# A change to a kernel

A Trainium2 kernel in raw Bass. Each change is traced through the code before it is run; then its result is given, and at the end why.

## The inputs

From the reference program:

~~~python
D_MODEL = 2048
BATCH = 1
SEQ = 256
DEPTH = 1
D_MIX = D_MODEL
HG_DK = 128
HG_DV = 128
HG_WIDTH = D_MIX // 2
HG_HEADS = HG_WIDTH // HG_DV
HG_QK = HG_HEADS * HG_DK
GDN_DK = 128
GDN_DV = 128
GDN_WIDTH = D_MIX - HG_WIDTH
GDN_HEADS = GDN_WIDTH // GDN_DV
GDN_QK = GDN_HEADS * GDN_DK
CONV_K = 4
CHUNK = 64
D_FF = 4 * D_MODEL
N_MOD = 6
EPS = 1e-6
HG_COLS = 2 * HG_QK + 2 * HG_WIDTH
GDN_CONV_CH = 2 * GDN_QK + GDN_WIDTH
GDN_COLS = GDN_CONV_CH + GDN_WIDTH + 2 * GDN_HEADS
IN_COLS = HG_COLS + GDN_COLS
HEAD_DIM = 64
Q_BLOCK = 128
RMS_EPS = 1e-6
MASK_VALUE = -1e30
ALIBI_MAX_EXP = 8.0
FOX_HEADS = 7
NSA_HEADS = 8
NSA_KV_GROUPS = 2
NSA_CMP_LEN = 32
NSA_CMP_STRIDE = 16
NSA_SEL_BLOCK = 64
NSA_TOP_N = 16
NSA_WINDOW = 512
NSA_FORCE_SCORE = 1e4
DIL_CONFIGS = ((128, 1), (512, 4), (2048, 16))
DIL_HEADS_PER_GROUP = 3
DIL_HEADS = DIL_HEADS_PER_GROUP * len(DIL_CONFIGS)
DIFF_HEADS = 4
DIFF_QK_DIM = 64
DIFF_V_DIM = 2 * DIFF_QK_DIM
NSA_KV = NSA_KV_GROUPS * HEAD_DIM
def setup_inputs(seed=0):
    out = dict(first_inputs(seed))
    for name, value in second_inputs(seed + 1).items():
        if name != "x":
            out[name + "_2"] = value
    return out
def setup_inputs(seed=0):
    import zlib
    import numpy as np
    out = dict(_drawn_inputs(seed))
    spreads = {}
    factors = {'post_mix_norm': 3.46,
     'pre_ffn_norm': 3.545,
     'post_ffn_norm': 3.823,
     'hg_norm': 4.441,
     'gdn_norm': 5.573,
     'ada_b_2': 2.953,
     'norm_mix_g_2': 8.0,
     'norm_ffn_g_2': 8.0,
     'fox_f_bias_2': 40.287,
     'nsa_cmp_pos_2': 7.829,
     'diff_lambda_2': 6.421,
     'diff_subln_g_2': 49.244,
     'final_norm_g_2': 21.22}
    for name, (base, spread) in spreads.items():
        noise = np.random.default_rng([zlib.crc32(name.encode()), seed]).standard_normal(out[name].shape)
        drawn = base * np.exp(spread * noise) if base else spread * noise
        out[name] = __import__('jax').numpy.asarray(drawn.astype(out[name].dtype))
    for name, factor in factors.items():
        out[name] = (out[name] * factor).astype(out[name].dtype)
    return out
~~~

## The kernel

This version passes the check below. Parts that the changes do not touch are left out, as marked.

~~~python
from contextlib import ExitStack
import numpy as np
import concourse.bass as bass
from concourse import mybir
ALU = mybir.AluOpType
ACT = mybir.ActivationFunctionType
AX = mybir.AxisListType
F32 = mybir.dt.float32
F32R = mybir.dt.float32r
I32 = mybir.dt.int32
P = 128
SEQ = 256
TT = SEQ // P
D = 2048
KT = D // P
# ... lines 16 to 21 left out
CW = 512
NT = CW // P
# ... lines 24 to 41 left out
        self.sem, self.n = sem, 0
# ... lines 43 to 106 left out
AK = 2
# ... lines 108 to 110 left out
AGROUPS = KT // AK
ADA_BANK = 7
def ada_column(which, chunk):
    return NMOD * which + NT * chunk
def add_bias(nc, core, which, chunk, chunks, bank=ADA_BANK):
    at, n = NT * chunk, NT * chunks
    bias = (C_BADA, C_BADA2)[which] + at
    sums = ada_column(which, chunk)
    return nc.vector.tensor_tensor(core.mod[:, which, at:at + n], core.ps[:, bank, sums:sums + n],
                                   core.cols[:, bias:bias + n], ALU.add)
# ... lines 121 to 125 left out
        ins = nc.tensor.matmul(core.ps[FOLD * g:FOLD * (g + 1), bank, column:column + NT * chunks], core.fold[:],
                               parts[:, :, g], start=True, stop=True, skip_group_check=True)
    return ins
class Ada:
    def __init__(self, ctx, nc, core, parts, turns, slots=ASLOTS, ring=None, acc=None, folded=True, rows=None):
        self.slots, self.landed, self.folded = slots, core.ada_landed[slots], folded
        self.nc, self.core, self.turns = nc, core, turns
# ... lines 133 to 153 left out
        _, which, chunk0, stride = self.parts[c]
# ... lines 155 to 157 left out
        w, _, chunk0, stride = self.parts[q // AGROUPS]
# ... lines 159 to 169 left out
        for load in range(self.slots, self.turns * n):
# ... lines 171 to 175 left out
        nc, core, n = self.nc, self.core, self.per_turn
        c, k = s // KT, s % KT
        which = self.parts[c][1]
# ... lines 179 to 211 left out
        nc, core = self.nc, self.core
        _, which, chunk0, stride = self.parts[c]
# ... lines 214 to 223 left out
        nc, core, chunks = self.nc, self.core, self.turns * self.per_turn
        pe.wait_ge(core.ada_sums_ready, self.chunks0 + chunks)
        for which, first, n, at in self.groups:
# ... lines 227 to 234 left out
        for _, which, chunk0, stride in self.parts:
# ... lines 236 to 244 left out
        kt = KG * kg + k
# ... lines 246 to 269 left out
        ins = nc.scalar.activation(core.hT[:, k, :], core.hT[:, k, :], ACT.Identity, bias=core.mod[:, 0, k:k + 1])
    return ins
SUMS_SETUP = 0
def phase_setup(nc, core, t, ada):
# ... lines 274 to 277 left out
    sq_ready, sums_ready, root_ready = core.norm_sems
    with ExitStack() as ctx:
        x_in, vec_in, c_in, small_in, ones_done, ident_done, vec_t, c_t, x_t, x_free, made = (
            ctx.enter_context(nc.semaphore(n)) for n in
# ... lines 282 to 284 left out
        block = ctx.enter_context(nc.Block())
        @block.sync
        def _(sp):
            rows = lambda a, r: a.rearrange("l n -> (l n)").rearrange("(r p) -> r p", p=P)
            sp.dma_start(c_rows[0:KT], rows(t["c"], KT)).then_inc(c_in, 16)
            sp.dma_start(c_rows[KT:2 * KT], rows(t["c_2"], KT)).then_inc(c_in, 16)
            sp.dma_start(x_rows, t["x"][0].rearrange("(t p) f -> p t f", p=P)).then_inc(x_in, 16)
            for n in range(4):
                ada.load(sp, 0, n)
            prefetch(sp, core, pe_stream)
            for n in range(4, FIRST_ASLOTS):
                ada.load(sp, 0, n)
            loads, groups = len(DVE_CHUNKS) * AGROUPS, pe_stream.groups
            rest = loads - FIRST_ASLOTS - LAST_LOADS
            for g in range(RING, groups):
                refill(sp, core, pe_stream, g // pe_stream.unit, g % pe_stream.unit)
                at = g - RING
                for n in range(rest * at // (groups - RING), rest * (at + 1) // (groups - RING)):
                    ada.load_when_free(sp, 0, FIRST_ASLOTS + n)
            prefetch(sp, core, core.streams["in_1"])
            for n in range(loads - LAST_LOADS, loads):
                ada.load_when_free(sp, 0, n)
        @block.gpsimd
        def _(pool):
            nc.gpsimd.memset(core.ident[:], 0.0).then_inc(core.pool.sem, 1)
            core.pool.n += 1
            pool.wait_ge(core.pool.sem, core.pool.n)
            nc.gpsimd.affine_select(out=core.ident[:], in_=core.ident[:], compare_op=ALU.not_equal, fill=1.0,
                                    base=0, pattern=[[-1, P]], channel_multiplier=1).then_inc(ident_done, 1)
            nc.gpsimd.memset(core.ones[:], 1.0).then_inc(ones_done, 1)
            pool.wait_ge(ones_done, 1)
            core.pool.link(pool, nc.gpsimd.memset(core.eps[:], EPS))
            core.pool.link(pool, nc.gpsimd.memset(core.one[:], 1.0))
            core.eps_made = core.pool.n
            core.pool.link(pool, nc.gpsimd.memset(core.fold[:], 0.0))
            for g in range(P // FOLD):
                core.pool.link(pool, nc.gpsimd.affine_select(
                    out=core.fold[:], in_=core.fold[:], compare_op=ALU.not_equal, fill=1.0, base=-FOLD * g,
                    pattern=[[-1, FOLD]], channel_multiplier=1))
            for n in range(len(LEVELS)):
                level_mask(nc, core, pool, core.up_mask, 0, n)
            core.pool.link(pool, nc.gpsimd.memset(core.pick[:], 0.0))
            core.pool.link(pool, nc.gpsimd.affine_select(
                out=core.pick[:], in_=core.pick[:], compare_op=ALU.not_equal, fill=1.0, base=0,
                pattern=[[-1, HH], [0, P]], channel_multiplier=1))
# ... lines 330 to 460 left out
    for _ in range(products):
        nc.tensor.matmul(core.ps[:, WARM_BANK, 0:P], core.ident[:], core.ones[:], start=True, stop=True)
def sum_tiles(nc, core, pe, bank, squares, tiles):
    for k in tiles:
        ins = nc.tensor.matmul(core.ps[:, bank, 0:SEQ], core.ones[:], squares(k), start=(k == 0), stop=(k == KT - 1),
                               skip_group_check=True)
# ... lines 467 to 469 left out
        self.nc, self.core, self.link, self.squares, self.ready = nc, core, link, squares, ready
# ... lines 471 to 479 left out
        for to, first, n in additions:
# ... lines 481 to 489 left out
        self.nc, self.core, self.link = nc, core, link
# ... lines 491 to 522 left out
    def __init__(self, nc, core, link, at, square_points, sum_points, gained=None, points=None, sum_point=None):
        self.nc, self.core, self.link, self.at, self.gained = nc, core, link, at, gained
# ... lines 525 to 568 left out
    def __init__(self, nc, core, link, gain, which, shift, scale, x_squares, y_squares=None, y=None, y_gain=None,
                 y_gate=None, last_y=None):
        self.nc, self.core, self.link, self.last_y = nc, core, link, last_y
        self.gain, self.which, self.shift, self.scale = gain, which, shift, scale
# ... lines 573 to 604 left out
        nc, core, v = self.nc, self.core, self.core.dve
# ... lines 606 to 617 left out
        nc, core, link, hT = self.nc, self.core, self.link, self.core.hT
# ... lines 619 to 655 left out
        self.nc, self.core, self.c = nc, core, c
# ... lines 657 to 686 left out
        nc, core = self.nc, self.core
# ... lines 688 to 751 left out
def phase_split_product(nc, core, name, following, last_step, evictions=None, ada=None, ada_turns=None, entry=None,
# ... lines 753 to 768 left out
    with ExitStack() as ctx:
# ... lines 770 to 777 left out
        block = ctx.enter_context(nc.Block())
# ... lines 779 to 818 left out
        def _(sp):
            load_rest(sp, core, st)
            if following:
                prefetch(sp, core, core.streams[following])
# ... lines 823 to 977 left out
        def _(pe):
# ... lines 979 to 986 left out
            def group(i, q):
# ... lines 988 to 992 left out
                for n, (ks, nts) in enumerate(batches):
# ... lines 994 to 1010 left out
                    for k in ks:
# ... lines 1012 to 1014 left out
                        for nt in nts:
                            ins = nc.tensor.matmul(rest(nt) if two else acc(c, nt), w[:, held, 1, nt * P:(nt + 1) * P],
                                                   x[:, kt, 0, :], start=False, stop=(kt == KT - 1),
                                                   skip_group_check=True)
# ... lines 1019 to 1022 left out
            def turn(i):
                for q in range(st.unit):
# ... lines 1025 to 1031 left out
                    for k in range(KG):
# ... lines 1033 to 1048 left out
                        for nt in range(NT):
                            nc.tensor.matmul(accs[nt], w[:, held, 0, cols[nt]], xk[:, 1, :], start=False, stop=False,
                                             skip_group_check=True)
# ... lines 1052 to 1069 left out
        if ada:
            @block.gpsimd
            def _(pool):
                if ring is not None:
                    pool.wait_ge(core.x_low, KT * (x0 + 1))
                ada.first_loads(pool)
                ada.other_loads(pool)
# ... lines 1077 to 1083 left out
class Banks:
    COUNT = 6
    def __init__(self, ctx, nc, uses):
# ... lines 1087 to 1092 left out
        self.filled = ctx.enter_context(nc.semaphore("bank_filled"))
# ... lines 1094 to 1097 left out
        before = self.at[name] - self.COUNT
# ... lines 1099 to 1103 left out
class Ring:
    def __init__(self, ctx, nc, name, banks):
        self.banks, self.order, self.at = banks, [], {}
        self.claimed, self.released = {"act": 0, "dve": 0}, {"act": 0, "dve": 0}
        self.filled = ctx.enter_context(nc.semaphore(f"{name}_filled"))
        self.emptied = {e: ctx.enter_context(nc.semaphore(f"{name}_emptied_{e}")) for e in self.claimed}
    def claim(self, pe, name, engine):
        before = len(self.order) - len(self.banks)
# ... lines 1112 to 1129 left out
class Pace:
# ... lines 1131 to 1134 left out
            yield
    def at(self, slot):
# ... lines 1137 to 1145 stand in the diff
LEVEL_SLOT, LEVEL_SLOTS, TURN_STEP_SLOT = 78, 15, 4
ADA_SUM_SLOT, TURN_SUM_SLOT, GATE_SLOT = 28, 18, 28
def phase_in_1(nc, core, w_ada, w_in):
    st = core.streams["in_1"]
    big, ps, hT = core.big, core.ps, core.hT
# ... lines 1151 to 1163 left out
    steps = ("sig_ready", "f_ready", "lf_ready", "k_ready", "scanned", "diff_ready", "exp_ready", "prod_ready",
             "sq_ready", "rs_ready", "silu_ready", "convolved", "conv_act", "qk_squared", "qk_rooted", "z_ready", "softplus", "gates_in",
# ... lines 1166 to 1170 left out
    with ExitStack() as ctx:
        s = {n: ctx.enter_context(nc.semaphore(n)) for n in steps}
        for_heads = Ring(ctx, nc, "hgrn_bank", (4, 5, 6))
        ring = flat(GG, HH).rearrange("p (s k n) -> p s k n", s=IN_1_ASLOTS, k=AK)
        x = ctx.enter_context(nc.sbuf_tensor("in_1_h_parts", [P, KT, 2, SEQ], F32R))
        w = ctx.enter_context(nc.sbuf_tensor("in_1_weight_parts", [P, KG, 2, CW], F32R))
        X = ctx.enter_context(nc.sbuf_tensor("scaled", [P, 2, HH * SEQ], F32))
        A = ctx.enter_context(nc.sbuf_tensor("attn_t", [P, HH, 3, P], F32))
        turn_ada = Ada(ctx, nc, core, [(w_ada, 0, TURN_CHUNK, 1)], 1, ASLOTS,
                       X[:].rearrange("p a b -> p (a b)").rearrange("p (s k n) -> p s k n", s=ASLOTS, k=AK),
                       A[:, 0:HH, :, :].rearrange("p h c t -> p (h c t)")[:, 0:2 * CW].rearrange(
                           "p (c z n) -> p c z n", c=1, z=2), folded=False)
        ada = Ada(ctx, nc, core, [(w_ada, 0, 2 * NT, 1)], LAST, IN_1_ASLOTS, ring,
# ... lines 1184 to 1188 left out
        block = ctx.enter_context(nc.Block())
# ... lines 1190 to 1194 left out
        @block.sync
        def _(sp):
            for g in range(RING, st.groups):
                i, q = g // st.unit, g % st.unit
                refill(sp, core, st, i, q)
                for n in AFTER_REFILL.get(q, ()):
                    if 1 <= i + n // st.unit < st.turns:
                        ada.load_when_free(sp, i - 1 + n // st.unit, n % st.unit)
            prefetch(sp, core, core.streams["out_1"])
        @block.tensor
        def _(pe):
            def gates():
# ... lines 1207 to 1209 left out
                for n in range(KT):
                    yield from pace.until(GATE_SLOT + n)
                    ins = nc.tensor.matmul(ps[0:2 * HH, bank, 0:SEQ], core.w_gates[:, n, :], hT[:, n, :],
                                           start=(n == 0), stop=(n == KT - 1), skip_group_check=True)
# ... lines 1214 to 1217 left out
                nc.tensor.matmul(ps[0:HH, bank, 0:SEQ], core.ident[0:2 * HH, HH:2 * HH], both_gates, start=True,
                                 stop=True, skip_group_check=True).then_inc(for_heads.filled, 1)
# ... lines 1220 to 1231 left out
            def level(l):
                for n in range(2 if l == 0 else 4):
# ... lines 1234 to 1237 left out
                    for j in range(4):
# ... lines 1239 to 1243 left out
                        ins = nc.tensor.matmul(ps[:, bank, j * P:(j + 1) * P], X[:, l % 2, k_at:k_at + P],
                                               X[:, l % 2, q_at:q_at + P], start=True, stop=True,
                                               skip_group_check=True)
# ... lines 1247 to 1258 left out
            def outputs():
                for n in range(4):
# ... lines 1261 to 1265 left out
                    for j in range(2):
# ... lines 1267 to 1270 left out
                        nc.tensor.matmul(out[:, P:SEQ], v0, A[:, h, 2, :], start=True, stop=False,
                                         skip_group_check=True)
                        ins = nc.tensor.matmul(out[:, P:SEQ], v1, A[:, h, 1, :], start=False, stop=True,
                                               skip_group_check=True)
                    ins.then_inc(for_heads.filled, 1)
            def mean_squares():
                for n in range(4):
                    yield from pace.until(mean_slot + 2 * n)
                    pe.wait_ge(s["sq_ready"], n + 1)
                    bank = for_heads.claim(pe, ("ss", n), "act")
                    nc.tensor.matmul(ps[:, bank, :], core.ones[:], X[:, 0, 512 * n:512 * n + 512], start=True,
                                     stop=True, skip_group_check=True).then_inc(for_heads.filled, 1)
            def key_squares():
                for n in range(8):
# ... lines 1285 to 1287 left out
                    nc.tensor.matmul(ps[:, bank, :], core.ones[:], rooted(n // 4)[:, 512 * (n % 4):512 * (n % 4) + 512],
                                     start=True, stop=True, skip_group_check=True).then_inc(for_heads.filled, 1)
# ... lines 1290 to 1321 left out
        def _(pool):
            tapped = core.rs
            turn_ada.first_loads(pool)
            turn_ada.other_loads(pool)
            pool.wait_ge(core.x_low, KT * (x0 + 1))
            pool.wait_ge(for_heads.emptied["act"], for_heads.release_of("gates"))
            for part, first in ((0, 0), (1, 0), (2, HH)):
                if part == 1:
                    pool.wait_ge(s["conv_act"], 1)
                if part == 2:
                    pool.wait_ge(s["diff_ready"], NL)
                evicted(pool, GQ + part * HH)
                for j in range(HH):
                    src, to = big[:, GQ + part * HH + j, :], hT[:, first + j, :]
                    weight = lambda tap: core.cols[:, C_CONV + tap * 3 * HH + part * HH + j:
                                                   C_CONV + tap * 3 * HH + part * HH + j + 1]
                    nc.gpsimd.tensor_scalar(to, src, weight(3), None, ALU.mult)
                    for tap in (2, 1, 0):
                        back = 3 - tap
                        core.pool.link(pool, nc.gpsimd.tensor_scalar(tapped[:, back:SEQ], src[:, 0:SEQ - back],
                                                                     weight(tap), None, ALU.mult))
                        ins = nc.gpsimd.tensor_tensor(to[:, back:SEQ], to[:, back:SEQ], tapped[:, back:SEQ], ALU.add)
                        core.pool.link(pool, ins)
                pool.sem_inc(s["convolved"], 1)
        @block.scalar
        def _(act):
# ... lines 1348 to 1426 left out
            def roots():
# ... lines 1428 to 1434 left out
                nc.scalar.activation(X[:, 1, :], X[:, 1, :], ACT.Exp, scale=-0.5).then_inc(s["rs_ready"], 1)
# ... lines 1436 to 1465 left out
        def _(dve):
            v = core.dve
            def last_factors():
# ... lines 1469 to 1473 left out
                dve.wait_ge(v.sem, v.n)
                v.link(dve, input_factors(nc, core, 8, KT))
            def last_shift():
                dve.wait_ge(core.ada_sums_taken, turn_ada.chunks0 + 2)
                add_bias(nc, core, 0, TURN_CHUNK, 1).then_inc(s["last_shift"], 1)
# ... lines 1479 to 1551 left out
            def gated():
                o, silu = hT[:, 0:HH, :].rearrange("p a b -> p (a b)"), flat(HG, HH)
                for m in range(2):
                    yield from pace.until(mean_slot + 17 + m)
                    half = slice(m * 1024, (m + 1) * 1024)
                    if m == 0:
                        dve.wait_ge(s["rs_ready"], 1)
# ... lines 1559 to 1575 left out
                for m in range(2):
                    yield from pace.until(mean_slot + 25 + m)
                    half = slice(m * 1024, (m + 1) * 1024)
                    if m == 0:
                        dve.wait_ge(s["silu_ready"], 1)
                        dve.wait_ge(v.sem, scaled)
# ... lines 1582 to 1628 left out
def phase_gdn(nc, core, w_ada):
    big, ps = core.big, core.ps
# ... lines 1631 to 1634 left out
    NI = len(inv_levels)
# ... lines 1636 to 1642 left out
    for l in range(NI):
# ... lines 1644 to 1649 left out
    with ExitStack() as ctx:
        banks = Banks(ctx, nc, uses)
        n_act = {name: banks.order[banks.at[name]][1] for name, e in uses if e == "act"}
        n_dve = {name: banks.order[banks.at[name]][1] for name, e in uses if e == "dve"}
# ... lines 1654 to 1662 stand in the diff
        gates = core.gates[:].rearrange("p (a t) -> p a t", a=2)
        pc = ctx.enter_context(nc.sbuf_tensor("gdn_token_cols", [P, 8, HH], F32))
# ... lines 1665 to 1676 left out
        ada = Ada(ctx, nc, core, [(w_ada, 0, chunk, 1) for chunk in GDN_CHUNKS], 1)
        block = ctx.enter_context(nc.Block())
        quad = lambda a, n: a[:, 4 * n:4 * n + 4, :]
        quad_ps = lambda name: ps[:, banks.bank(name), :].rearrange("p (n t) -> p n t", t=P)
        half_ps = lambda name, n: quad(ps[:, banks.bank(name), :].rearrange("p (n t) -> p n t", t=HP), n)
        EDGES = (slice(0, HP), slice(HP, P))
# ... lines 1683 to 1688 stand in the diff
                                    base=0, pattern=[[1, P]], channel_multiplier=-1)
            core.pool.link(pool, nc.gpsimd.affine_select(out=strict[:], in_=core.ones[:], compare_op=ALU.is_gt,
                                                         fill=0.0, base=0, pattern=[[1, P]], channel_multiplier=-1))
            made["strict"] = core.pool.n
            ada.first_loads(pool)
            for edge in EDGES:
                core.pool.link(pool, nc.gpsimd.tensor_copy(up_square[edge, 1:, :], core.up_mask[edge, 1:, edge]))
            for n in reversed(range(1, len(LEVELS))):
                level_mask(nc, core, pool, low_mask, 1, n)
                for edge in EDGES:
                    core.pool.link(pool, nc.gpsimd.tensor_copy(low_square[edge, n, :], low_mask[edge, n, edge]))
                made[n] = core.pool.n
                if n == len(LEVELS) - 1:
                    nc.gpsimd.memset(U[LOW, :, TOP], 0.0).then_inc(cleared, 1)
                    pool.wait_ge(cleared, 1)
                if n in (4, 2):
                    for load in range(4 + (4 - n), 6 + (4 - n)):
                        ada.load_when_free(pool, 0, load)
            for load in range(8, len(GDN_CHUNKS) * AGROUPS):
                ada.load_when_free(pool, 0, load)
        @block.scalar
        def _(act):
# ... lines 1711 to 1736 left out
                    ins = nc.scalar.activation(KTOK[:, 4 * n + j, :], quad_ps(("kt", n))[:, j, :], ACT.Copy,
                                               scale=pc[:, 5, 4 * n + j:4 * n + j + 1])
                ins.then_inc(banks.emptied["act"], 1)
            for l in range(NI):
                for n in range(4):
                    banks.wait_filled(act, ("p", l, n))
                    rows_of = LOW if l == NI - 1 else slice(0, P)
# ... lines 1744 to 1751 left out
                if l == 0:
                    nc.scalar.activation(GB, GB, ACT.Exp).then_inc(eg_bc, 1)
# ... lines 1754 to 1761 left out
            for n in range(4):
                banks.wait_filled(act, ("o", n))
                pso = ps[:, banks.bank(("o", n)), :]
                nc.scalar.activation(BB[:, 512 * n:512 * n + 512], pso, ACT.Square).then_inc(sq_ready, 1)
# ... lines 1766 to 1769 left out
            act.wait_ge(a.sem, a.n)
            for n in range(4):
                nc.scalar.activation(GB[:, 512 * n:512 * n + 512], GB[:, 512 * n:512 * n + 512], ACT.Exp, scale=-0.5
                                     ).then_inc(rs_ready, 1)
        @block.tensor
        def _(pe):
# ... lines 1776 to 1802 left out
            fill_products("kk", k_all, 0, 2)
            fill_rows(4, HH)
            fill_products("kk", k_all, 2, 4)
# ... lines 1806 to 1811 stand in the diff
                    fill(("nt", n), [(half_ps(("nt", n), 0)[e, j, :], NTb[e, m, e], core.ident[e, e], True, True)
                                     for j, m in in_quad(n) for e in EDGES])
# ... lines 1814 to 1817 left out
            for l in range(NI):
                for n in range(4):
# ... lines 1820 to 1824 left out
                    if l < NI - 1:
                        fill(("p", l, n), [(p[e, j, :], NTb[e, m, e], T[e, m, :], True, True)
                                           for j, m in in_quad(n) for e in EDGES])
# ... lines 1828 to 1833 stand in the diff
                    if l < NI - 1:
                        fill(("d", l, n), [(d[e, j, :], UD[e, m, :], P1[e, m, :], True, True)
# ... lines 1836 to 1841 stand in the diff
                if l == 0:
                    fill_products("qk", q_all, 0, 4)
            pe.wait_ge(r0_ready, 2 * HH)
            for n in range(2):
                pe.wait_ge(banks.emptied["dve"], n_dve[("d", NI - 1, 2 * n + 1)])
# ... lines 1847 to 1856 left out
            for n in range(2):
                pe.wait_ge(r1_ready, n + 1)
                fill(("vn1", n), [(quad_ps(("vn1", n))[:, j, :], U[:, 2 * (4 * n + j) + 1, :],
                                   value(1, 4 * n + j), True, True) for j in range(4)])
            pe.wait_ge(qd_ready, 1)
            pe.wait_ge(qkm_ready, 1)
# ... lines 1863 to 1873 left out
            for n in range(4):
                pe.wait_ge(sq_ready, n + 1)
                fill(("ss", n), [(ps[:, banks.bank(("ss", n)), :], core.ones[:], BB[:, 512 * n:512 * n + 512],
# ... lines 1877 to 1879 left out
        @block.vector
        def _(dve):
            v = core.dve
            half_of = lambda a, half: a[:, half * 1024:(half + 1) * 1024]
            NTb, BBb = as_blocks(NT_), as_blocks(BB)
# ... lines 1885 to 1901 left out
            def strict_products(half, masked):
# ... lines 1903 to 1905 left out
                dve.wait_ge(v.sem, masked)
                for n in range(2 * half, 2 * half + 2):
                    dve.wait_ge(banks.emptied["dve"], n_dve[("kk", n)])
                    nc.vector.tensor_tensor(quad(NTb, n), quad(NTb, n), quad(BBb, n), ALU.mult).then_inc(nt_ready, 1)
# ... lines 1910 to 1925 left out
            dve.wait_ge(core.pool.sem, made["strict"])
# ... lines 1927 to 1932 left out
            dve.wait_ge(v.sem, identities)
            dve.wait_ge(core.pool.sem, made[len(LEVELS) - 1])
# ... lines 1935 to 1950 left out
            for l, L in enumerate(inv_levels[:-1]):
                m = LEVELS.index(L)
                dve.wait_ge(core.pool.sem, made[m])
                for n in range(4):
# ... lines 1955 to 1960 left out
                    sum_steps(LEVEL_STEPS[l])
# ... lines 1962 to 1964 left out
                if l == 1:
                    dve.wait_ge(banks.emptied["dve"], n_dve[("qk", 3)])
                    nc.vector.tensor_tensor(as_blocks(QK), as_blocks(QK), bcast(incl[:], 2 * HH), ALU.mult
                                            ).then_inc(qkm_ready, 1)
                if l == 2:
                    dve.wait_ge(eg_bc, 1)
                    nc.vector.tensor_tensor(QD, big[:, GQ:GQ + HH, P:SEQ],
                                            GB.rearrange("p (h t) -> p h t", t=SEQ)[:, :, P:SEQ], ALU.mult
                                            ).then_inc(qd_ready, 1)
            dve.wait_ge(cleared, 1)
            for n in range(4):
                dve.wait_ge(banks.emptied["dve"], n_dve[("d", NI - 2, n)])
                for edge in EDGES:
                    nc.vector.tensor_copy(quad(U, n)[edge, :, edge], quad(UD, n)[edge])
            for n in range(4):
                banks.wait_filled(dve, ("d", NI - 1, n))
                nc.vector.tensor_copy(quad(U, n)[TOP, :, LOW], half_ps(("d", NI - 1, n), 1)[TOP]
                                      ).then_inc(banks.emptied["dve"], 1)
            sum_steps(STEPS_BEFORE_KEYS)
            dve.wait_ge(r0_ready, 2 * HH)
            for n in range(2):
# ... lines 1986 to 1993 left out
                dve.sem_inc(r1_ready, 1)
            sum_steps(STEPS_BEFORE_OUTPUTS)
# ... lines 1996 to 1998 left out
            for n, at in enumerate(quarters):
                dve.wait_ge(sq_ready, n + 1)
# ... lines 2001 to 2003 left out
            sum_steps(KT * len(GDN_CHUNKS) - done)
            for n, at in enumerate(quarters):
                dve.wait_ge(banks.emptied["dve"], n_dve[("o", n)])
                dve.wait_ge(rs_ready, n + 1)
# ... lines 2008 to 2013 stand in the diff
        gate_ready, gate_used = (ctx.enter_context(nc.semaphore(n)) for n in ("gate_ready", "gate_used"))
        nc.vector.sem_inc(gate_used, NT)
# ... lines 2016 to 2020 left out
class ColumnSquares(XSquares):
    def sum(self, pe, tiles):
        for k in tiles:
            for t in range(TT):
                ins = self.nc.tensor.matmul(self.core.ps[:, SUMS_COLUMNS, t:t + 1],
                                            self.squares(k)[:, t * P:(t + 1) * P], self.core.ones[:, 0:1],
                                            start=(k == 0 and t == 0), stop=(k == KT - 1 and t == TT - 1),
                                            skip_group_check=True)
# ... lines 2029 to 2034 left out
def phase_write_out(nc, core, link, x_squares, out):
# ... lines 2036 to 2039 left out
    with ExitStack() as ctx:
# ... lines 2041 to 2043 left out
        block = ctx.enter_context(nc.Block())
# ... lines 2045 to 2050 left out
        @block.tensor
        def _(pe):
            for n in range(NB - 2):
                turn(pe, n)
            pe.wait_ge(link.x_squared, link.adds + 8)
            x_squares.sum(pe, range(12, 16)).then_inc(link.x_summed, 1)
            for n in range(NB - 2, NB):
                pe.wait_ge(gained, 1)
                if n == NB - 1:
                    pe.wait_ge(link.root, link.roots + 1)
                turn(pe, n)
# ... lines 2062 to 2064 left out
        @block.scalar
        def _(act):
            x_squares.square(6)
            act.wait_ge(link.x_summed, link.sums + 1)
            nc.scalar.activation(rs[:], core.ps[:, SUMS_COLUMNS, 0:TT], ACT.Sqrt, bias=core.eps[:], scale=1.0 / D
                                 ).then_inc(link.root, 1)
            act.wait_ge(link.x_scaled, link.tiles + 1)
            for n in range(0, NB, 2):
                act.wait_ge(turned, n + 1)
                dst, src, scale = block_of(n)
                nc.scalar.activation(dst, src, ACT.Copy, scale=scale).then_inc(copied_act, 1)
        @block.vector
        def _(dve):
            for k in range(12, 16):
                ins = nc.vector.tensor_scalar(core.hT[:, k, :], core.xT[:, k, :],
                                              core.cols[:, C_FINAL + k:C_FINAL + k + 1], None, ALU.mult)
            ins.then_inc(gained, 1)
            dve.wait_ge(link.root, link.roots + 1)
            nc.vector.reciprocal(rs[:], rs[:]).then_inc(link.x_scaled, 1)
            dve.wait_ge(link.x_scaled, link.tiles + 1)
            for n in range(1, NB, 2):
                dve.wait_ge(turned, n + 1)
                dst, src, scale = block_of(n)
                nc.vector.tensor_scalar(dst, src, scale, None, ALU.mult).then_inc(copied_dve, 1)
        @block.sync
        def _(sp):
            rows = out[0].rearrange("(t p) f -> p t f", p=P)
            for n in range(4):
                t, f = n % 2, 1024 * (n // 2)
                if t == 0:
                    sp.wait_ge(copied_act, 2 * (n // 2) + 2)
                else:
                    sp.wait_ge(copied_dve, 2 * (n // 2) + 2)
                sp.dma_start(rows[:, t, f:f + 1024], y[:, t, f:f + 1024]).then_inc(stored, 16)
            sp.wait_ge(stored, 64)
# ... lines 2100 to 2148 left out
        at, width, _ = IN_2[2 * i + q // 4]
# ... lines 2150 to 2187 left out
MOD_CHUNK, MOD_CHUNKS, MOD_SLOT, MOD_SLOTS, MOD_RING = 12, 8, 56, 20, 4
MOD_STEPS, MOD_SUM = 13, 14
def phase_mixer(nc, core, entry, mix, t, w_ada_2):
    st = core.streams["in_2"]
    g0, x0 = core.split_groups, core.split_phases
    big, ps, tok = core.big, core.ps, tokens(core)
# ... lines 2194 to 2206 left out
    with ExitStack() as ctx:
# ... lines 2208 to 2228 left out
        mod_ring = spare[:, 0:8, :].rearrange("p a b -> p (a b)").rearrange("p (s n) -> p s n", s=MOD_RING)
        mod_acc = spare[:, 8:12, :].rearrange("p a b -> p (a b)").rearrange("p (s n) -> p s n", s=2)
        mod_landed = [ctx.enter_context(nc.semaphore(f"mod_landed_{n}")) for n in range(MOD_RING)]
# ... lines 2232 to 2235 left out
        block = ctx.enter_context(nc.Block())
        @block.sync
        def _(sp):
            for g in range(RING, st.groups):
                refill(sp, core, st, g // TURN, g % TURN)
            prefetch(sp, core, core.streams["out_2"])
        @block.tensor
        def _(pe):
# ... lines 2244 to 2297 left out
            def modulation():
                yield from pace.until(MOD_SLOT + MOD_SLOTS * (MOD_CHUNKS - 1) + MOD_SUM)
                bank = for_turned.claim(pe, "modulation", "dve")
                pe.wait_ge(s["mod_summed"], MOD_CHUNKS)
                fold_rows(nc, core, bank, 0, mod_rows[:]).then_inc(for_turned.filled, 1)
# ... lines 2303 to 2317 left out
            def pack(n):
                start = PACK_SLOTS[n]
                kind, maps, _, _ = packs[n]
                for m in range(0, len(maps), 2):
# ... lines 2322 to 2326 left out
                    for c, (a, b) in enumerate(halves):
                        for out, (qt, kt, half, (table, _)) in zip(outs, two):
                            rows = slice(half * HD, (half + 1) * HD)
                            ins = nc.tensor.matmul(out[:, a:b], big[rows, qt, c * P:(c + 1) * P], big[rows, kt, 0:b - a],
                                                   start=(c == 0), stop=(table != "fox" and c == 1),
                                                   skip_group_check=True)
                            if c and table != "fox":
                                ins.then_inc(for_scores.filled, 1)
                    for out, (_, _, _, (table, h)) in zip(outs, two):
                        if table == "fox":
                            nc.tensor.matmul(out[:, 0:PAIRED], core.pick[0:FOX, h, :], fox_row, start=False, stop=True,
                                             skip_group_check=True).then_inc(for_scores.filled, 1)
# ... lines 2339 to 2348 left out
                for u, pair in enumerate(pairs[n]):
# ... lines 2350 to 2356 left out
                    for y, (row, width, terms) in enumerate(pair):
# ... lines 2358 to 2368 left out
                        for z, (a, b, lhsT, rhs) in enumerate(parts):
                            ins = nc.tensor.matmul(ps[0:height, bank, y * SEQ + a:y * SEQ + b], lhsT, rhs,
                                                   start=(z == 0), stop=(z == len(parts) - 1),
                                                   skip_group_check=True)
# ... lines 2373 to 2376 left out
            for c, banks in enumerate(chunks):
                chunk_width = IN_2[c][1]
                for kt in range(KT):
# ... lines 2380 to 2386 left out
                    for u, units in enumerate(banks):
# ... lines 2388 to 2390 left out
                        for j, ((kind, at, width, *_), part, col, n) in enumerate(units):
# ... lines 2392 to 2397 left out
                            for i, (a, b) in enumerate(((1, 0), (0, 1), (0, 0))):
                                ins = nc.tensor.matmul(out, stationary[:, a], moving[:, b],
                                                       start=(kt == 0 and i == 0 and j == 0),
                                                       stop=(kt == KT - 1 and i == 2 and j == len(units) - 1),
                                                       skip_group_check=True)
# ... lines 2403 to 2543 left out
        def _(pool):
            nc.gpsimd.iota(disti[:, 0:P], [[-1, P]], base=0, channel_multiplier=1)
            nc.gpsimd.iota(disti[:, P:PAIRED], [[-1, SEQ]], base=P, channel_multiplier=1)
            nc.gpsimd.iota(cmpi, [[P, TT], [-16, N_CMP]], base=-31, channel_multiplier=1).then_inc(s["iota_done"], 1)
            core.pool.link(pool, nc.gpsimd.memset(far, FAR))
            nc.gpsimd.memset(blk, 0.0)
            nc.gpsimd.memset(mix.VC[:], 0.0).then_inc(s["masks_ready"], 1)
            pool.wait_ge(s["dist_f"], 1)
            for n in range(4):
                for c, (lo, hi) in enumerate(halves):
                    nc.gpsimd.affine_select(out=mix.dist[:, n, lo:hi], in_=mix.dist[:, n, lo:hi], compare_op=ALU.is_ge,
                                            fill=FAR, base=P * c, pattern=[[-1, hi - lo]], channel_multiplier=1)
            nc.gpsimd.affine_select(out=mix.valid_cmp[:], in_=mix.dist_cmp[:], compare_op=ALU.is_ge, fill=FAR,
                                    base=-31, pattern=[[P, TT], [-16, N_CMP]], channel_multiplier=1
                                    ).then_inc(s["causal_done"], 1)
            pool.wait_ge(s["causal_done"], 1)
            nc.gpsimd.affine_select(out=mix.dist[:, 1, P:PAIRED], in_=mix.dist[:, 1, P:PAIRED], compare_op=ALU.is_ge,
                                    fill=FAR, base=0, pattern=[[1, SEQ]], channel_multiplier=-1
                                    ).then_inc(s["causal_done"], 1)
            for_scores.wait_filled(pool, "hidden")
            v = w_ada_2.rearrange("(k p) n -> p k n", p=P)
            for step in range(KT * MOD_CHUNKS):
                n, k = step // KT, step % KT
                if step >= MOD_RING:
                    pool.wait_ge(s["mod_steps"], step - MOD_RING + 1)
                pool.dma_start(mod_ring[:, step % MOD_RING, :], v[:, k, (MOD_CHUNK + n) * CW:(MOD_CHUNK + n + 1) * CW]
                               ).then_inc(mod_landed[step % MOD_RING], 16)
        @block.vector
        def _(dve):
# ... lines 2573 to 2651 left out
            def modulation(n):
                for k in range(KT):
                    yield from pace.until(MOD_SLOT + MOD_SLOTS * n + MOD_STEPS * k // KT)
                    step = KT * n + k
                    number = core.c_act[:, KT + k:KT + k + 1]
                    if k == 0 and n:
                        dve.wait_ge(s["mod_summed"], n)
                    dve.wait_ge(mod_landed[step % MOD_RING], 16 * (step // MOD_RING + 1))
                    if k < 2:
                        nc.vector.tensor_scalar(mod_acc[:, k, :], mod_ring[:, step % MOD_RING, :], number, None, ALU.mult
                                                ).then_inc(s["mod_steps"], 1)
                    else:
                        dve.wait_ge(s["mod_steps"], step - 1)
                        nc.vector.scalar_tensor_tensor(
                            out=mod_acc[:, k % 2, :], in0=mod_ring[:, step % MOD_RING, :], scalar=number,
                            in1=mod_acc[:, k % 2, :], op0=ALU.mult, op1=ALU.add).then_inc(s["mod_steps"], 1)
                dve.wait_ge(s["mod_steps"], KT * (n + 1))
                v.link(dve, nc.vector.tensor_tensor(mod_acc[:, 0, :], mod_acc[:, 0, :], mod_acc[:, 1, :], ALU.add))
                v.link(dve, nc.vector.transpose(mod_acc[:, 1, :], mod_acc[:, 0, :]))
                nc.vector.tensor_reduce(mod_rows[:, n, :], mod_acc[:, 1, :].rearrange("p (b j) -> p b j", j=FOLD), AX.X,
                                        ALU.add).then_inc(s["mod_summed"], 1)
                if n < MOD_CHUNKS - 1:
                    return
                yield from pace.until(MOD_SLOT + MOD_SLOTS * n + MOD_SUM + 4)
                bank, at, end = for_turned.wait_filled(dve, "modulation"), NT * MOD_CHUNK, NT * (MOD_CHUNK + MOD_CHUNKS)
                nc.vector.tensor_tensor(core.mod[:, 1, at:end], ps[:, bank, 0:end - at],
                                        core.cols[:, C_BADA2 + at:C_BADA2 + end], ALU.add
                                        ).then_inc(for_turned.releases("dve", "modulation"), 1)
# ... lines 2680 to 2781 left out
class LateHeads:
    BANK = 5
    def __init__(self, nc, core, squared, summed, root, scaled, squares_at, roots_at):
        self.nc, self.core = nc, core
# ... lines 2786 to 2791 left out
    def sums(self, pe):
        pe.wait_ge(self.squared, 1)
        for n in range(2):
            self.nc.tensor.matmul(self.core.ps[:, self.BANK + n, :], self.core.ones[:],
                                  self.squares[:, 512 * n:512 * n + 512], start=True, stop=True,
                                  skip_group_check=True).then_inc(self.summed, 1)
# ... lines 2798 to 2824 left out
        core = Core()
        sb = lambda name, shape, dt=F32: ctx.enter_context(nc.sbuf_tensor(name, shape, dt))
        sem = lambda name: ctx.enter_context(nc.semaphore(name))
        core.ps = ctx.enter_context(nc.psum_tensor("accumulators", [P, 8, 512], F32))
        core.xT = sb("x_t", [P, KT, SEQ])
        core.hT = sb("h_t", [P, KT, SEQ])
        core.big = sb("wide", [P, 64, SEQ])
        core.ring = sb("weights", [P, RING, KG, CW])
        core.rows_ring = core.ring[:].rearrange("p s k n -> p s (k n)").rearrange("p s (k n) -> p s k n", n=2 * CW)
        core.cols = sb("small_vectors", [P, N_VEC])
        core.mod = sb("modulation", [P, 2, NMOD])
        core.c_act = sb("c_act", [P, 2 * KT])
        core.aff = sb("affine", [P, 1, KT])
        core.rs = sb("inv_rms", [P, SEQ])
        core.ident, core.ones = (sb(n, [P, P]) for n in ("ident", "ones"))
        core.pick = sb("pick", [HH, HH, P])
        core.eps, core.one = sb("eps", [P, 1]), sb("one", [P, 1])
        core.fold = sb("fold", [P, FOLD])
        core.used = sem("weights_used")
        core.landed = [[sem(f"weights_landed_{s}_half_{h}") for h in range(HALVES)] for s in range(RING)]
        core.free = [sem("low_accumulators_free"), sem("high_accumulators_free")]
        core.tile_ready, core.relu_steps = sem("tile_ready"), sem("relu_steps")
        core.act, core.dve, core.pool = (Chain(sem(f"{n}_steps")) for n in ("scalar", "vector", "pool"))
        core.x_high, core.x_low, core.high_ready, core.low_ready, core.parts_used = (
            sem(n) for n in ("x_high_ready", "x_low_ready", "high_ready", "low_ready", "parts_used"))
        core.split_groups, core.split_phases = 0, 0
        core.tiles_ready_n, core.claimed = 0, [0, 0]
        core.rests_out, core.rests_n = sem("rests_out"), 0
        core.ada_chunks, core.ada_folded = 0, 0
        core.ada_folds = sem("ada_folds")
        core.norm_sems = [sem(n) for n in ("squares_ready", "sums_ready", "root_ready")]
        core.scaled = sem("input_scaled")
        core.ada_landed = {n: [sem(f"ada_landed_{n}_{s}") for s in range(n)] for n in (IN_1_ASLOTS, ASLOTS, FIRST_ASLOTS)}
        core.ada_landed_n = {IN_1_ASLOTS: 0, ASLOTS: 0, FIRST_ASLOTS: 0}
        core.ada_steps, core.ada_sums_ready, core.ada_sums_taken = (
            sem(f"ada_{n}") for n in ("steps", "sums_ready", "sums_taken"))
        core.streams, at = {}, 0
# ... lines 2862 to 2864 left out
        w_ada, w_ada_2 = t["w_ada"][0], t["ada_w_2"][0]
# ... lines 2866 to 2967 left out
~~~

## The check

Each version is built for the chip and then run in the instruction-level simulator with its race detector on. The run must end, and the outputs must be finite and agree with the reference within bounds. A version can fail by a data race, a semaphore race, a deadlock, NaN or inf, wrong values, a read of memory that it has not written, or a refusal by the build. The simulator fills memory that was never written with NaN and refuses most reads of bytes that still belong to an earlier tile. The race detector takes semaphore waits and drains, with what follows from them, as order. Queue order serves between TensorE's matmuls and transposes, except in the row-tile case below; on another engine it does not order a compute instruction's write after an earlier compute instruction's read, whatever the distance. It also counts as data races, when nothing orders them, two engines on one PSUM bank and 32-partition quadrant, reads included; two matmuls from different row tiles of one tiling mode into one bank and quadrant; and two Pool instructions in which different Q7 cores both read or both write the same 16 partitions, the cores being counted from each operand's start partition. A wait on an engine's compute instruction covers its earlier compute instructions. Most reads of SBUF or PSUM bytes last written under another tensor's name are refused, padding included.

## Change 1, to the kernel above

~~~diff
--- before.py
+++ after.py
@@ -1137,9 +1137,9 @@
         self.slot = slot
         for program in self.programs:
             next(program, None)
-GDN_CHUNKS = (15, 16, 17)
-LEVEL_STEPS = (2, 2, 2, 2, 2)
-STEPS_BEFORE_KEYS, STEPS_BEFORE_OUTPUTS = 5, 2
+GDN_CHUNKS, GDN_PE_CHUNK = (15, 16), 17
+LEVEL_STEPS = (2, 2, 1, 1, 1)
+STEPS_BEFORE_KEYS, STEPS_BEFORE_OUTPUTS = 2, 1
 AFTER_REFILL = {2: (2, 3), 3: (4,), 4: (5,), 5: (6, 7), 6: (8,), 7: (9,)}
 X_HIGH_SLOTS = {0: (0,), 3: (1,), 6: (2,), 22: (3,)}
 X_LOW_SLOTS = {0: (0,), 3: (1,), 8: (2,), 23: (3,)}
@@ -1654,9 +1654,12 @@
         sem = lambda n: ctx.enter_context(nc.semaphore(n))
         silu_ready, eg_ready, \
             g1_ready, g1_exp, nt_ready, tu_ready, r0_ready, eg_bc, qd_ready, sq_ready, \
-            rs_ready, r1_ready, qkm_ready, cleared = (sem(n) for n in (
+            rs_ready, r1_ready, qkm_ready, cleared, mod_used, *mod_landed = (sem(n) for n in (
                 "silu_gg_ready", "eg_ready", "g1_ready", "g1_exp", "nt_ready", "tu_ready", "r0_ready",
-                "eg_bc", "qd_ready", "sq_ready", "rs_ready", "r1_ready", "qkm_ready", "inverse_cleared"))
+                "eg_bc", "qd_ready", "sq_ready", "rs_ready", "r1_ready", "qkm_ready", "inverse_cleared", "pe_modulation_used",
+                "pe_modulation_landed_0", "pe_modulation_landed_1"))
+        mod_columns = w_ada.rearrange("(g k p) n -> p g k n", p=P, k=AK)[:, :, :, GDN_PE_CHUNK * CW:(GDN_PE_CHUNK + 1) * CW]
+        mod_at = ada_column(0, GDN_PE_CHUNK)
         W = ctx.enter_context(nc.sbuf_tensor("gdn_work", [P, 5, HH * SEQ], F32))
         G1, QK, NT_, GB, BB = (W[:, n, :] for n in range(5))
         rows = ctx.enter_context(nc.sbuf_tensor("gdn_rows", [HH, 2, SEQ], F32))
@@ -1683,6 +1686,14 @@
         TOP, LOW = EDGES
         as_blocks = lambda a: a.rearrange("p (n t) -> p n t", t=P)
         made = {}
+        mod_ring = BB.rearrange("p (s k n) -> p s k n", s=2, k=AK)
+        @block.sync
+        def _(sp):
+            sp.wait_ge(nt_ready, 4)
+            for load in range(AGROUPS):
+                if load >= 2:
+                    sp.wait_ge(mod_used, load - 1)
+                sp.dma_start(mod_ring[:, load % 2], mod_columns[:, load]).then_inc(mod_landed[load % 2], 16)
         @block.gpsimd
         def _(pool):
             nc.gpsimd.affine_select(out=incl[:], in_=core.ones[:], compare_op=ALU.is_ge, fill=0.0,
@@ -1806,6 +1817,18 @@
             NTb = as_blocks(NT_)
             def in_quad(n):
                 return [(j, 4 * n + j) for j in range(4)]
+            def modulation(point):
+                kt = point // 2
+                load = kt // AK
+                if point % (2 * AK) == 0:
+                    pe.wait_ge(mod_landed[load % 2], 16 * (load // 2 + 1))
+                for j in (2 * (point % 2), 2 * (point % 2) + 1):
+                    ins = nc.tensor.matmul(ps[:, ADA_BANK, mod_at + j:mod_at + j + 1],
+                                           mod_ring[:, load % 2, kt % AK, j * P:(j + 1) * P], core.c_act[:, kt:kt + 1],
+                                           start=(kt == 0 and j == 0), stop=(kt == KT - 1 and j == NT - 1),
+                                           skip_group_check=True)
+                if point % (2 * AK) == 2 * AK - 1:
+                    ins.then_inc(mod_used, 1)
             for half in range(2):
                 for n in range(2 * half, 2 * half + 2):
                     pe.wait_ge(nt_ready, n + 1)
@@ -1828,6 +1851,8 @@
                     else:
                         fill(("p", l, n), [(p[LOW, j, :], NTb[TOP, m, LOW], T[TOP, m, :], True, True)
                                            for j, m in in_quad(n)])
+                    if 1 <= l < NI - 1:
+                        modulation(8 * (l - 1) + n)
                 for n in range(4):
                     pe.wait_ge(banks.emptied["act"], n_act[("p", l, n)])
                     d, dt = half_ps(("d", l, n), 0), half_ps(("d", l, n), 1)
@@ -1836,6 +1861,8 @@
                                            for j, m in in_quad(n) for e in EDGES]
                              + [(dt[e, j, :], P1[e, m, :], UD[e, m, :], True, True)
                                 for j, m in in_quad(n) for e in EDGES])
+                        if l:
+                            modulation(8 * (l - 1) + 4 + n)
                     else:
                         fill(("d", l, n), [(dt[TOP, j, :], P1[LOW, m, :], UD[LOW, m, :], True, True)
                                            for j, m in in_quad(n)])
@@ -2008,6 +2035,8 @@
                 v.mark(nc.vector.tensor_tensor(o[:, at], o[:, at], GB[:, at], ALU.mult))
             dve.wait_ge(v.sem, v.n)
             ada.add_biases(dve)
+            dve.wait_ge(mod_used, AGROUPS)
+            add_bias(nc, core, 0, GDN_PE_CHUNK, 1)
 def phase_swiglu(nc, core, entry, w_ada_2):
     with ExitStack() as ctx:
         gate, sums = (ctx.enter_context(nc.sbuf_tensor(n, [P, NT, SEQ], F32)) for n in ("gate", "up_sums"))
~~~

### Trace

1. Hunks in order.
 - Constants: `GDN_CHUNKS` drops 17 and `GDN_PE_CHUNK = 17` is new. `LEVEL_STEPS` becomes (2,2,1,1,1); the two later step counts become 2 and 1.
 - Semaphores: `mod_used` and two `mod_landed` are added, with the source view `mod_columns` and `mod_at = ada_column(0, 17)`.
 - `mod_ring` is a view of `BB`, and a new sync program sends eight DMAs into it.
 - Tensor program: `modulation(point)` is defined, writing PSUM bank 7, columns `mod_at + j`.
 - It is called in the p loop and in the d loop.
 - Vector program: a wait on `mod_used` and one more `add_bias` at the end.

2. Vector step count. `sum_steps(LEVEL_STEPS[l])` stands by its indent in `for n in range(4)`, under `inv_levels[:-1]`. Before: 4·10 = 40, plus 5 and 2 is 47, against 16·3 = 48, leaving 1 for the tail. Now: 4·(2+2+1+1+1) = 28, plus 2 and 1 is 31, against 16·2 = 32, again leaving 1. `sum_steps(KT * len(GDN_CHUNKS) - done)` takes the rest; `done` is set in left-out lines, and the pattern is kept.

3. Can the Pool loads deadlock with fewer steps? After `first_loads`, the loop sends loads 4 and 5 at n=4, loads 6 and 7 at n=2, then 8 to 15. If there are four slots, load 4 needs load 0 consumed (2 steps) and load 7 needs load 3 consumed (8 steps). Levels 0 and 1 keep two steps per n, so 16 steps are reached as before by the end of level 1, ahead of the later mask waits. From load 8 on, no mask comes after the loads. The loop bound is now `2 * AGROUPS` = 16 loads, each giving two steps: 32. The slot count is not printed, but the steps that matter to masks are unchanged.

4. How many modulation points run? `LEVEL_STEPS` has five entries for `inv_levels[:-1]`, so NI = 6. `1 <= l < NI - 1` gives l = 1..4. The p calls give points 8(l-1)+n, the d calls 8(l-1)+4+n, in that order on the queue: 0..31, ascending. Point 0: kt 0, j 0 and 1. Point 1: kt 0, j 2 and 3. Point 17: kt 8, load 4, j 2 and 3. Point 31: kt 15, load 7, j 2 and 3, with stop. All 16·4 products run once. Increments of `mod_used` fall at points 3, 7, ..., 31: eight, which equals AGROUPS.

5. Ring handshake. Loads 0 and 1 go out at once after `nt_ready` 4. Load 2 waits `mod_used` ≥ 1, which comes when load 0's last matmul completes at point 3; load 7 waits 6, set when load 5 has been used. The tensor side waits `mod_landed[load % 2]` ≥ 16·(load//2+1): load 0 asks 16, load 2 asks 32 on slot 0, load 7 asks 64 on slot 1. Can two DMAs in flight share one semaphore, which the Trainium skill on DMA warns lets a count fill early? Load 2 is issued only after load 0 has landed and been used, so each slot's semaphore has one DMA in flight. The sync program depends only on `nt_ready` and `mod_used`, and point 0 comes after `nt_ready`, so no cycle forms.

6. Is `BB` free at that time? `BB` holds 2048 elements per partition; `s=2, k=2` leaves n = 512, so the view fits exactly. The printed reader is `nc.vector.tensor_tensor(quad(NTb, n), quad(NTb, n), quad(BBb, n), ALU.mult).then_inc(nt_ready, 1)` for n = 0..3, so a wait for 4 follows all four reads on the Vector engine, and through them the writers of `BB`. The next printed writer is the scalar `ACT.Square` into `BB[:, 512 * n...]`, after `banks.wait_filled(act, ("o", n))`. That fill is a tensor instruction after point 31 in the queue, so the matmul reads and, through their landed waits, the DMA writes are ordered before it. Lines 1910 to 1950 are left out; no printed line there names another use of `BB`.

7. Addressing. "(g k p) n" makes row (2g+k)·128+p, so `mod_ring[:, load % 2, kt % AK]` holds rows kt·128+p. `c_act[:, kt:kt+1]` is the first condition's column kt. Output partition m of column j gets element 17·512 + 128j + m, the same layout that `add_bias` expects: it reads columns 68 to 71 and writes `core.mod[:, 0, 68:72]`. Both operands are SBUF F32, stationary 128×128, moving 128×1, output one fp32 column in PSUM: legal for the tensor engine.

8. Do the written-bits hold? `start` is true only at kt 0, j 0. The Trainium skill on PSUM says that this clears the bits of the whole bank over the written quadrants, so j = 1..3 at kt 0 find clear bits and overwrite, and later kt add. With `start` on every j, earlier columns would lose their bits and later be overwritten instead of added to, but that is not what is written. A second `start=True` in bank 7 amid points 0 to 31 would break the sums. The phase's own `ada` folds with `start=True`, but it waits for sums that the Vector engine finishes only in the step tail, after `sq_ready`, itself after the o fills. So the fold cannot pass its wait before point 31 has been issued, and clearing bits later leaves columns 68..71 intact as data. Its own columns are 60..67.

9. Bank conflicts. `Banks.COUNT = 6`, and bank 7 is the ada bank; which six banks the class gives is left out. No printed scalar or vector line in the level loop touches bank 7. The final `add_bias` comes after `ada.add_biases(dve)`, which reads the folded sums, so the tensor engine's folds are over; `dve.wait_ge(mod_used, AGROUPS)` covers the last product. The level fills use half-array row tiles, but in other banks, so no two row tiles meet in bank 7.

10. End of phase. The last `add_bias` carries no increment. Its reads of bank 7 and its write of `core.mod` end with the block; the columns of chunk 17 are not used by a printed line of this phase. What closing a Block emits is not printed, and later readers sit in other blocks.

11. Space: no tensor is added, and three semaphores live only in this phase. The pool total of semaphores cannot be formed from the printed lines.

12. Weighing. No fault was found in counts, waits, layout or PSUM flags. The riskiest new access is the DMA into `BB`; it is closed before by `sp.wait_ge(nt_ready, 4)` and after by `banks.wait_filled(act, ("o", n))`. What remains is an unseen use of `BB` or bank 7. The forecast is that the version passes.

Verdict before the run: it passes the check (chance of passing: 82 in 100).

### Result

The version passed the check. It also gave the right result on a Trainium2 chip.

## Why change 1 passed

A near version failed with a semaphore race:

~~~text
SemaphoreRace: PE (I-7937) waits for semaphore $192 pe_modulation_landed >= 16, which can be met by SP (I-7427) (incremented it to 16) and also by SP (I-7428) (incremented it to 32): on hardware the wait may pass after either.
~~~

From that version to this one:

~~~diff
--- before.py
+++ after.py
@@ -1655,8 +1655,8 @@
         silu_ready, eg_ready, \
             g1_ready, g1_exp, nt_ready, tu_ready, r0_ready, eg_bc, qd_ready, sq_ready, \
-            rs_ready, r1_ready, qkm_ready, cleared, mod_landed, mod_used = (sem(n) for n in (
+            rs_ready, r1_ready, qkm_ready, cleared, mod_used, *mod_landed = (sem(n) for n in (
                 "silu_gg_ready", "eg_ready", "g1_ready", "g1_exp", "nt_ready", "tu_ready", "r0_ready",
-                "eg_bc", "qd_ready", "sq_ready", "rs_ready", "r1_ready", "qkm_ready", "inverse_cleared", "pe_modulation_landed",
-                "pe_modulation_used"))
+                "eg_bc", "qd_ready", "sq_ready", "rs_ready", "r1_ready", "qkm_ready", "inverse_cleared", "pe_modulation_used",
+                "pe_modulation_landed_0", "pe_modulation_landed_1"))
         mod_columns = w_ada.rearrange("(g k p) n -> p g k n", p=P, k=AK)[:, :, :, GDN_PE_CHUNK * CW:(GDN_PE_CHUNK + 1) * CW]
         mod_at = ada_column(0, GDN_PE_CHUNK)
@@ -1694,5 +1694,5 @@
                 if load >= 2:
                     sp.wait_ge(mod_used, load - 1)
-                sp.dma_start(mod_ring[:, load % 2], mod_columns[:, load]).then_inc(mod_landed, 16)
+                sp.dma_start(mod_ring[:, load % 2], mod_columns[:, load]).then_inc(mod_landed[load % 2], 16)
         @block.gpsimd
         def _(pool):
@@ -1822,5 +1822,5 @@
                 load = kt // AK
                 if point % (2 * AK) == 0:
-                    pe.wait_ge(mod_landed, 16 * (load + 1))
+                    pe.wait_ge(mod_landed[load % 2], 16 * (load // 2 + 1))
                 for j in (2 * (point % 2), 2 * (point % 2) + 1):
                     ins = nc.tensor.matmul(ps[:, ADA_BANK, mod_at + j:mod_at + j + 1],
~~~

The place where this could most easily have broken is the two-slot load ring. The sync program sends loads 0 and 1 with no wait between them, so both DMAs are in flight together. In the near version both incremented one `mod_landed`, and the tensor engine waited for `16 * (load + 1)`. For load 0 that is 16, and the message says that this value can be met by SP (I-7427), which brought the count to 16, or by SP (I-7428), which brought it to 32. They are loads 0 and 1: the one `sp.dma_start` line is the only one that increments `mod_landed`, and it issues the loads in order.

The Trainium skill on DMA states the rule: up to 16 engines add their increments independently, so a later DMA's early increments can fill the count while the earlier one's data is still landing. It asks for one semaphore per in-flight slot.

Here `.then_inc(mod_landed[load % 2], 16)` gives each slot its own semaphore, and the wait becomes `16 * (load // 2 + 1)`. Within a slot, `sp.wait_ge(mod_used, load - 1)` holds load 2 until load 0 has been used, so no slot has two DMAs in flight. The waits per slot are 16, 32, 48, 64 for four loads each, and they match.

The trace in hindsight. The forecast was right. Step 5 decided it: it asked whether two DMAs in flight can share a semaphore and closed that with the slot semaphores and `mod_used`, which is just what the near version's message concerns. Recounted: 28 + 2 + 1 = 31 of 32 vector steps, 32 modulation points, 64 matmuls, eight `mod_used` increments, columns 68 to 71; all hold.

Steps 2, 3, 6 and 9 rested partly on left-out lines: `done`, the slot count, other uses of `BB`, and the banks that `Banks` gives. The pass settles those doubts for the simulator, and the chip run gave the right result.

To carry over. When a change adds a DMA ring with more than one load in flight, check that each slot has its own landed semaphore, that the wait counts loads per slot, and that a slot is reloaded only after a wait on its last use.
